# A change to a kernel

A Trainium2 kernel in Tile. Each change is traced through the code before it is run; then its result is given, and at the end why.

## The inputs

From the reference program:

~~~python
D_MODEL = 1024
BATCH = 1
SEQ = 1024
DEPTH = 1
DEC_BATCH = 1
DEC_SEQ = 32
PAST_LEN = 1024
CHUNK = 64
Q_BLOCK = 128
N_HEADS_A = D_MODEL // 256
HEAD_DIM_A = 64
V_DIM_A = 2 * HEAD_DIM_A
QK_WIDTH = N_HEADS_A * 2 * HEAD_DIM_A
WIDTH_A = N_HEADS_A * V_DIM_A
WIDTH_B = D_MODEL - WIDTH_A
A_COLS = 2 * QK_WIDTH + WIDTH_A
IN_COLS = A_COLS + 2 * WIDTH_B
CONV_WIDTH = 31
CONV_PAD = CONV_WIDTH - 1
D_FF = 4 * D_MODEL
N_BUCKETS = 32
MAX_DISTANCE = 128
EPS = 1e-6
NEG_INF = -1e30
kernel_name = 'hymba_diffattn_conformer_stream_step'
_drawn_inputs = setup_inputs
def setup_inputs(seed: int = 0) -> dict:
    key = jax.random.key(seed)
    ks = jax.random.split(key, 24)
    n = jax.random.normal
    f = jnp.float32
    H = N_HEADS_A
    return {
        'x_prompt': n(ks[0], (BATCH, SEQ, D_MODEL), f),
        'x_sample': n(ks[1], (DEC_BATCH, DEC_SEQ, D_MODEL), f),
        'cache_k': n(ks[2], (DEPTH, DEC_BATCH, PAST_LEN, H, 2 * HEAD_DIM_A), f),
        'cache_v': n(ks[3], (DEPTH, DEC_BATCH, PAST_LEN, H, V_DIM_A), f),
        'state_conv': 0.5 * n(ks[4], (DEPTH, DEC_BATCH, CONV_PAD, WIDTH_B), f),
        'rel_bias': 0.5 * n(ks[5], (N_BUCKETS, H), f),
        'ln1_g': 1.0 + 0.05 * n(ks[6], (DEPTH, D_MODEL), f),
        'w_in': n(ks[7], (DEPTH, D_MODEL, IN_COLS), f) * D_MODEL ** -0.5,
        'lambda_q1': 0.1 * n(ks[8], (DEPTH, HEAD_DIM_A), f),
        'lambda_k1': 0.1 * n(ks[9], (DEPTH, HEAD_DIM_A), f),
        'lambda_q2': 0.1 * n(ks[10], (DEPTH, HEAD_DIM_A), f),
        'lambda_k2': 0.1 * n(ks[11], (DEPTH, HEAD_DIM_A), f),
        'subln_g': 1.0 + 0.05 * n(ks[12], (DEPTH, V_DIM_A), f),
        'w_dw': n(ks[13], (DEPTH, CONV_WIDTH, WIDTH_B), f) * CONV_WIDTH ** -0.5,
        'b_dw': 0.02 * n(ks[14], (DEPTH, WIDTH_B), f),
        'conv_ln_g': 1.0 + 0.05 * n(ks[15], (DEPTH, WIDTH_B), f),
        'conv_ln_b': 0.02 * n(ks[16], (DEPTH, WIDTH_B), f),
        'w_out': n(ks[17], (DEPTH, WIDTH_A + WIDTH_B, D_MODEL), f) * (WIDTH_A + WIDTH_B) ** -0.5,
        'ln2_g': 1.0 + 0.05 * n(ks[18], (DEPTH, D_MODEL), f),
        'w_up': n(ks[19], (DEPTH, D_MODEL, D_FF), f) * D_MODEL ** -0.5,
        'w_down': n(ks[20], (DEPTH, D_FF, D_MODEL), f) * D_FF ** -0.5,
        'ln_f_g': 1.0 + 0.05 * n(ks[21], (D_MODEL,), f),
    }
def setup_inputs(seed=0):
    import zlib
    import numpy as np
    out = dict(_drawn_inputs(seed))
    spreads = {}
    factors = {'lambda_k1': 8.0, 'lambda_q2': 8.0, 'b_dw': 4.026, 'conv_ln_b': 7.218}
    for name, (base, spread) in spreads.items():
        noise = np.random.default_rng([zlib.crc32(name.encode()), seed]).standard_normal(out[name].shape)
        drawn = base * np.exp(spread * noise) if base else spread * noise
        out[name] = __import__('jax').numpy.asarray(drawn.astype(out[name].dtype))
    for name, factor in factors.items():
        out[name] = (out[name] * factor).astype(out[name].dtype)
    return out
~~~

## The kernel

This version passes the check below. Parts that the changes do not touch are left out, as marked.

~~~python
from collections import deque
from contextlib import ExitStack
import concourse.bass as bass
import concourse.tile as tile
from concourse import mybir
from concourse._compat import with_exitstack
F32 = mybir.dt.float32
F32R = mybir.dt.float32r
AF = mybir.ActivationFunctionType
ALU = mybir.AluOpType
AX = mybir.AxisListType
P = 128
D = 1024
KC = D // P
NT = 1024
NS = 32
TOK = NT + NS
H = 4
HD = 64
VD = 128
WB = 512
DFF = 4096
CW = 31
PAD = CW - 1
EPS = 1e-6
BIG = 1e30
LAM_INIT = 0.2
GRP = ((0, 384), (384, 384), (768, 288))
TT = [(P * j, P, j // 3, P * (j % 3)) for j in range(8)] + [(NT, NS, 2, 256)]
ORDER, ATT_RATE, CONV_OFF, TAIL_RATE = "a0b1cd23", 4, 3000, 4
OUT_OFF, LN_RATE, LN_AT, TL = 1000, 7, 18, True
C_ID, C_SC, C_M, C_CUT, C_J, C_OH, C_SS, C_END = 0, 128, 192, 194, 0, 128, 512, 640
@with_exitstack
def hybrid_step(ctx: ExitStack, tc: tile.TileContext, t):
    nc = tc.nc
    PS = bass.MemoryType.PSUM
    cp = ctx.enter_context(tc.tile_pool(name="cp", bufs=1))
    act = ctx.enter_context(tc.tile_pool(name="act", bufs=1))
    bigp = ctx.enter_context(tc.tile_pool(name="bigp", bufs=8))
    psS = ctx.enter_context(tc.tile_pool(name="psS", bufs=2, space=PS))
    psM = ctx.enter_context(tc.tile_pool(name="psM", bufs=2, space=PS))
    psT = ctx.enter_context(tc.tile_pool(name="psT", bufs=2, space=PS))
    dram = ctx.enter_context(tc.tile_pool(name="dram", bufs=1, space=bass.MemoryType.DRAM))
    dma = nc.sync.dma_start
    x_p, x_s = t["x_prompt"][0], t["x_sample"][0]
    w_in, w_out = t["w_in"][0], t["w_out"][0]
    w_up, w_down = t["w_up"][0], t["w_down"][0]
    def split(pool, raw, kc, n, eng=None):
        hi = pool.tile([P, kc, n], F32R, tag="whi", name="whi")
        nc.scalar.activation(hi[:], raw, AF.Copy)
        lo = pool.tile([P, kc, n], F32R, tag="wlo", name="wlo")
        (eng or nc.vector).tensor_tensor(lo[:], raw, hi[:].bitcast(F32), ALU.subtract)
        return hi, lo
    def load_block(w, c0, ks=range(KC), eng=None, early=False):
        r = {}
        rp, rt = (tTp, "tT") if early else (rawp, "raw")
        for q in range(0, len(ks), 4):
            kk = ks[q : q + 4]
            n = len(kk)
            raw = rp.tile([P, 4, P], F32, tag=rt, name="raw")
            dma(raw[:, :n], w[P * kk[0] : P * kk[0] + P * n, c0 : c0 + P].rearrange("(c p) n -> p c n", p=P))
            hi, lo = split(wp, raw[:, :n], n, P, eng)
            for c, k in enumerate(kk):
                r[k] = (hi[:, c, :], lo[:, c, :])
        return r
    def load_piece(src):
        kc, n = src.shape[1], src.shape[2]
        raw = wp2.tile([P, kc, n], F32, tag="raw", name="raw", bufs=3)
        dma(raw[:], src)
        return split(wp2, raw[:], kc, n)
    def load_cols(w, c0, n=256, order=(0, 1)):
        r = {}
        for q in order:
            hi, lo = load_piece(w[512 * q : 512 * q + 512, c0 : c0 + n].rearrange("(c p) n -> p c n", p=P))
            for c in range(4):
                r[4 * q + c] = (hi[:, c, :], lo[:, c, :])
        return r
    def products(out, w, ks, cols, xh, xl, k_outer=False):
        seq = [(a, b, k) for a, b in ((0, xh), (0, xl), (1, xh)) for k in ks]
        if k_outer:
            seq.sort(key=lambda e: ks.index(e[2]))
        for i, (a, b, k) in enumerate(seq):
            nc.tensor.matmul(out, w[k][a][:, cols], b[k], start=i == 0, stop=i == len(seq) - 1)
    def out_psum():
        a = psS.tile([P, 2, 512], F32, tag="S", name="pa")
        b = psM.tile([P, 512], F32, tag="mm", name="pb")
        views = [a[:, 0, 0:384], a[:, 1, 0:384], b[:, 0:288]]
        return a[:, :, 0:384], b[:, 0:288], views
    bg = deque()
    def later(fn, off):
        p = tc.cur_priority
        tc.cur_priority = p + off
        fn()
        tc.cur_priority = p
    def tick(n):
        for _ in range(n):
            if bg:
                bg.popleft()()
    cst = cp.tile([P, C_CUT], F32, tag="cst", name="cst")
    mhalf = cp.tile([P, 4], F32, tag="mhalf", name="mhalf")
    ones = cp.tile([P, 1], F32, tag="ones", name="ones")
    nc.gpsimd.memset(mhalf[:], -0.5)
    nc.gpsimd.memset(ones[:], 1.0)
    ident = cst[:, C_ID : C_ID + P]
    def act_tiles(nm):
        hi = [act.tile([P, KC, w], F32R, tag=f"ah{g}", name=f"{nm}h{g}") for g, (_, w) in enumerate(GRP)]
        lo = [act.tile([P, KC, w], F32R, tag=f"al{g}", name=f"{nm}l{g}") for g, (_, w) in enumerate(GRP)]
        return hi, lo
    x2 = [None] * KC
    ph1 = ExitStack()
    accp = ph1.enter_context(tc.tile_pool(name="accp", bufs=4))
    up_ = ph1.enter_context(tc.tile_pool(name="up", bufs=2))
    d0p = ph1.enter_context(tc.tile_pool(name="d0p", bufs=1))
    stp = ph1.enter_context(tc.tile_pool(name="stp", bufs=2))
    ldp = ph1.enter_context(tc.tile_pool(name="ldp", bufs=2))
    tTp = ph1.enter_context(tc.tile_pool(name="tTp", bufs=2))
    rawp = ph1.enter_context(tc.tile_pool(name="rawp", bufs=2))
    wp = ph1.enter_context(tc.tile_pool(name="wp", bufs=4))
    w2 = ph1.enter_context(tc.tile_pool(name="w2", bufs=4))
    w4 = ph1.enter_context(tc.tile_pool(name="w4", bufs=5))
    vp = ph1.enter_context(tc.tile_pool(name="vp", bufs=2))
    sm = ph1.enter_context(tc.tile_pool(name="sm", bufs=4))
    def small_params():
        cs2 = tTp.tile([P, C_END], F32, tag="tT", name="cs2")
        dma(cs2[:], t["cst2"])
        rows = tTp.tile([P, 640], F32, tag="tT", name="rows")
        dma(rows[0:4, 0:P], t["b_dw"].rearrange("o (r p) -> (o r) p", p=P))
# ... lines 128 to 130 left out
        dma(rows[20:21, 0:P], t["subln_g"])
        dma(rows[0:CW, P : P + WB], t["w_dw"][0])
        st = ldp.tile([P, WB], F32, tag="ld", name="st")
        dma(st[0:PAD, :], t["state_conv"][0, 0])
        ps = psT.tile([P, 512], F32, tag="tp", name="pprm")
        nc.tensor.transpose(ps[:, 0:21], rows[0:21, 0:P], ident[0:21, 0:21])
        for c in range(4):
            nc.tensor.transpose(ps[:, 32 + 32 * c : 63 + 32 * c], rows[0:CW, P + P * c : 2 * P + P * c], ident[0:CW, 0:CW])
            nc.tensor.transpose(ps[:, 160 + 32 * c : 190 + 32 * c], st[0:PAD, P * c : P * c + P], ident[0:PAD, 0:PAD])
        pcol = cp.tile([P, 21], F32, tag="pcol", name="pcol")
        nc.vector.tensor_copy(pcol[:], ps[:, 0:21])
        nc.vector.tensor_scalar(pcol[:, 4:12], ps[:, 4:12], 0.5, None, ALU.mult)
        nc.vector.tensor_scalar(pcol[:, 20:21], ps[:, 20:21], 1.0 - LAM_INIT, None, ALU.mult)
        wdw = cp.tile([P, 4, 48], F32, tag="wdw", name="wdw")
        wt = ps[:, 32:160].rearrange("p (c k) -> p c k", c=4)
        nc.vector.tensor_scalar(wdw[:, :, 16:32], wt[:, :, 0:31:2], 0.5, None, ALU.mult)
        nc.vector.tensor_scalar(wdw[:, :, 32:47], wt[:, :, 1:31:2], 0.5, None, ALU.mult)
        nc.vector.tensor_tensor(wdw[:, :, 0:15], wdw[:, :, 16:31], wdw[:, :, 32:47], ALU.add)
        nc.vector.tensor_copy(wdw[:, :, 15:16], wdw[:, :, 31:32])
        st2 = cp.tile([P, 4, 32], F32, tag="st2", name="st2")
        nc.vector.tensor_scalar(
            st2[:, :, 0:PAD], ps[:, 160:288].rearrange("p (c k) -> p c k", c=4)[:, :, 0:PAD], 2.0, None, ALU.mult
        )
        lq = w2.tile([P, 4, HD], F32, tag="w2", name="lq")
        for i, nm in enumerate(("lambda_q1", "lambda_k1", "lambda_q2", "lambda_k2")):
            dma(lq[:, i, :], t[nm].broadcast_to([P, HD]))
        ld = sm.tile([P, 4], F32, tag="ld", name="ld", bufs=1)
# ... lines 158 to 162 left out
        neglam = cp.tile([P, 2], F32, tag="neglam", name="neglam")
        nc.vector.tensor_scalar(ld[:, 0:1], ld[:, 2:3], LAM_INIT, None, ALU.add)
        nc.vector.tensor_tensor(neglam[:, 0:1], ld[:, 3:4], ld[:, 0:1], ALU.subtract)
        nc.vector.scalar_tensor_tensor(
            neglam[:, 1:2], cst[:, C_M + 1 : C_M + 2], neglam[:, 0:1], cst[:, C_M : C_M + 1], ALU.mult, ALU.add
        )
        rb = sm.tile([32, H], F32, tag="rb", name="rb", bufs=1)
        dma(rb[:], t["rel_bias"])
        pb = psT.tile([P, 512], F32, tag="tp", name="pbv")
        nc.tensor.matmul(pb[0:H, 0:384], rb[:], cs2[0:32, C_OH : C_OH + 384], start=True, stop=True)
        bv = w2.tile([H, 384], F32, tag="w2", name="bv")
        nc.vector.tensor_copy(bv[:], pb[0:H, 0:384])
        bvd = dram.tile([H, 384], F32, tag="bvd", name="bvd")
        dma(bvd[:], bv[:])
        hk = w4.tile([P, H, 256], F32, tag="w4", name="hk")
        hs = w2.tile([64, 2, 160], F32, tag="w2", name="hs")
# ... lines 179 to 184 left out
        nbd = dram.tile([H, P, 256], F32, tag="nbd", name="nbd")
        for h2 in range(2):
            pn = psT.tile([P, 512], F32, tag="tp", name="pn")
            nc.tensor.matmul(
                pn[:], cs2[:, C_J : C_J + P], hk[:, 2 * h2 : 2 * h2 + 2, :].rearrange("p h k -> p (h k)"),
                start=True, stop=True,
            )
            nb = w2.tile([P, 2, 256], F32, tag="w2", name="nb")
# ... lines 193 to 195 left out
        pn = psT.tile([P, 512], F32, tag="tp", name="pn2")
        nc.tensor.matmul(
            pn[:, 0:320], cs2[0:64, C_SS : C_SS + P], hs[:].rearrange("p h k -> p (h k)"), start=True, stop=True
        )
        sb = w2.tile([P, 2, 160], F32, tag="w2", name="sb")
        nc.vector.tensor_copy(sb[:].rearrange("p h k -> p (h k)"), pn[:, 0:320])
        sbd = dram.tile([P, 2, 160], F32, tag="sbd", name="sbd")
        dma(sbd[:], sb[:])
        return pcol, wdw, st2, neglam, nbd, sbd
    hTh, hTl = act_tiles("hT")
    hx = [([hTh[g][:, k, :] for k in range(KC)], [hTl[g][:, k, :] for k in range(KC)]) for g in range(3)]
    xts = {}
    def x_load(j):
        c0, n, g, gc = TT[j]
        xts[j] = w4.tile([P, D], F32, tag="w4", name="xt")
        dma(xts[j][:n], x_p[c0 : c0 + n] if n == P else x_s)
    def x_tile(j):
        c0, n, g, gc = TT[j]
        xt = xts[j]
        xn = accp.tile([P, D], F32, tag="acc", name="xn")
        ss = sm.tile([P, 1], F32, tag="ss", name="ss")
        nc.scalar.activation(xn[:n], xt[:n], AF.Square, accum_out=ss[:n])
        rs = sm.tile([P, 1], F32, tag="rs", name="rs")
        nc.vector.tensor_scalar(rs[:n], ss[:n], 1.0 / D, EPS, ALU.mult, ALU.add)
        nc.gpsimd.tensor_tensor(rs[:n], rs[:n], mhalf[:n, 0:1], ALU.pow)
        nc.vector.scalar_tensor_tensor(xn[:n], xt[:n], rs[:n], g1b[:n], ALU.mult, ALU.mult)
        ps = psS.tile([P, 8, P], F32, tag="S", name="pst")
        for k in range(KC):
            nc.tensor.transpose(ps[:, k, :n], xn[:n, P * k : P * k + P], ident[:n, :n])
        nc.scalar.activation(hTh[g][:, :, gc : gc + n], ps[:, :, :n], AF.Copy)
        nc.vector.tensor_tensor(
            hTl[g][:, :, gc : gc + n], ps[:, :, :n], hTh[g][:, :, gc : gc + n].bitcast(F32), ALU.subtract
        )
    acc = [None] * 4
    u2s = [None] * 4
    tT = {}
    kq = {}
    Vh, kns, qbs = {}, {}, {}
    vn = {}
    nbs = {}
    def dense(w, kind, ix, g):
        c0, n = GRP[g]
        pt = psM.tile([P, 512], F32, tag="mm", name="pm")
        ps = pt[:, 0:n]
        products(ps, w, range(KC), slice(0, P), *hx[g])
        if kind == "b":
            if g == 0:
                u2s[ix] = up_.tile([P, 1116], F32, tag="u2", name="u2")
            u2 = u2s[ix]
            m = min(n, NT - c0)
            nc.scalar.activation(u2[:, PAD + c0 : PAD + c0 + m], ps[:, 0:m], AF.Tanh, scale=0.5)
            if m < n:
                nc.scalar.activation(u2[:, 1084:1116], ps[:, m:n], AF.Tanh, scale=0.5)
        elif kind == "a":
            u2 = u2s[ix]
            m = min(n, NT - c0)
            us = u2[:, PAD + c0 : PAD + c0 + m]
            nc.vector.scalar_tensor_tensor(us, us, 1.0, ps[:, 0:m], ALU.add, ALU.mult)
            if m < n:
                us = u2[:, 1084:1116]
                nc.vector.scalar_tensor_tensor(us, us, 1.0, ps[:, m:n], ALU.add, ALU.mult)
        elif kind == "q":
            if g == 0:
                kq["q", ix] = kq_tiles()
                qbs[ix] = vp.tile([P, 2, NS], F32, tag="qb", name="qb", bufs=3)
                nc.gpsimd.memset(qbs[ix][:], 0.0)
            hi, lo = kq["q", ix]
            m = min(n, NT - c0)
            nc.scalar.activation(hi[:, c0 : c0 + m], ps[:, 0:m], AF.Copy, scale=-0.125)
            nc.vector.scalar_tensor_tensor(
                lo[:, c0 : c0 + m], ps[:, 0:m], -0.125, hi[:, c0 : c0 + m].bitcast(F32), ALU.mult, ALU.subtract
            )
            if m < n:
                for h2 in range(2):
                    r = slice(HD * h2, HD * h2 + HD)
                    nc.scalar.activation(qbs[ix][r, h2, :], ps[r, m:n], AF.Copy, scale=-0.125)
        else:
            if g == 0:
                tT[kind, ix] = tTp.tile([P, TOK], F32, tag="tT", name="tT")
            nc.scalar.activation(tT[kind, ix][:, c0 : c0 + n], ps, AF.Copy)
    def natural(src, ps, half):
        for s in range(4):
            c0 = 512 * half + P * s
            nc.tensor.transpose(ps[:, P * s : P * s + P], src[:, c0 : c0 + P], ident)
    def kq_tiles():
        return [bigp.tile([P, TOK], F32R, tag="big", name=nm) for nm in ("kqh", "kql")]
    def kq_split(src):
        hi, lo = kq_tiles()
        nc.scalar.activation(hi[:, 0:NT], src[:, 0:NT], AF.Copy)
        nc.vector.tensor_tensor(lo[:, 0:NT], src[:, 0:NT], hi[:, 0:NT].bitcast(F32), ALU.subtract)
        return hi, lo
    def dense_end(kind, ix):
        if kind == "a":
            u2 = u2s[ix]
            nc.gpsimd.memset(u2[:, 0:PAD], 0.0)
            nc.vector.tensor_copy(u2[:, 1054:1084], st2[:, ix, 0:PAD])
            ps = psM.tile([P, 512], F32, tag="mm", name="pco")
            nc.tensor.transpose(ps[0:PAD, 0:P], u2[:, 1024:1054], ident)
            nc.tensor.transpose(ps[0:PAD, P : 2 * P], u2[:, 1086:1116], ident)
            co = stp.tile([32, 256], F32, tag="st", name="co")
            nc.scalar.activation(co[0:PAD, :], ps[0:PAD, 0 : 2 * P], AF.Copy, scale=0.5)
            dma(t["o_conv_prompt"][0, 0, :, P * ix : P * ix + P], co[0:PAD, 0:P])
            dma(t["o_conv_sample"][0, 0, :, P * ix : P * ix + P], co[0:PAD, P : 2 * P])
            for j in range(49):
                later(lambda: conv_step(ix, j), CONV_OFF)
            if ix == 3:
                for g in range(3):
                    for j in range(3 * g, 3 * g + 3):
                        bg.append(lambda j=j: ln_tile(j))
                    for cb in range(4):
                        bg.append(lambda g=g, cb=cb: ln_back(g, cb))
        elif kind == "k":
            kT = tT.pop(("k", ix))
            kq["k", ix] = kq_split(kT)
            kns[ix] = vp.tile([P, NS], F32, tag="kns", name="kns", bufs=3)
            nc.vector.tensor_copy(kns[ix][:], kT[:, NT:TOK])
            for half in range(2):
                ps = psM.tile([P, 512], F32, tag="mm", name="pk")
                natural(kT, ps, half)
                st = stp.tile([P, 4, P], F32, tag="st", name="stk")
                nc.scalar.activation(st[:].rearrange("p j d -> p (j d)"), ps[:], AF.Copy)
                dma(
                    t["o_k_prompt"][0, 0, 512 * half : 512 * half + 512, ix, :].rearrange("(j p) d -> p j d", p=P),
                    st[:],
                )
            ps = psM.tile([P, 512], F32, tag="mm", name="pk2")
            nc.tensor.transpose(ps[0:NS, 0:P], kT[:, NT:TOK], ident)
            st = stp.tile([P, P], F32, tag="st", name="stk2")
            nc.scalar.activation(st[0:NS, 0:P], ps[0:NS, 0:P], AF.Copy)
            dma(t["o_k_sample"][0, 0, :, ix, :], st[0:NS, 0:P])
        elif kind == "v":
            vT = tT.pop(("v", ix))
            nbs[ix] = vp.tile([P, 256], F32, tag="nb", name="nb")
            dma(nbs[ix][:], nbd[ix])
            Vh[ix] = vp.tile([P, 8, P], F32, tag="V", name="V")
            for half in range(2):
                ps = psM.tile([P, 512], F32, tag="mm", name="pv")
                natural(vT, ps, half)
                nc.scalar.activation(Vh[ix][:, 4 * half : 4 * half + 4, :], ps[:].rearrange("p (j d) -> p j d", j=4), AF.Copy)
            ps = psM.tile([P, 512], F32, tag="mm", name="pv2")
            nc.tensor.transpose(ps[0:NS, 0:P], vT[:, NT:TOK], ident)
            vn[ix] = vp.tile([NS, P], F32, tag="vn", name="vn")
            nc.scalar.activation(vn[ix][:], ps[0:NS, 0:P], AF.Copy)
            dma(t["o_v_prompt"][0, 0, :, ix, :].rearrange("(j p) d -> p j d", p=P), Vh[ix][:])
            dma(t["o_v_sample"][0, 0, :, ix, :], vn[ix][:])
    NY, NE = 543, 558
    d0s = {}
    def conv_step(cb, j):
        u0, u1 = u2s[cb][:, 0:1116:2], u2s[cb][:, 1:1116:2]
        if j == 0:
            acc[cb] = accp.tile([P, 1088], F32, tag="acc", name="acc")
        y0, y1 = acc[cb][:, 0:1086:2], acc[cb][:, 1:1086:2]
        wt = wdw[:, cb, :]
        if j == 0:
            nc.vector.tensor_scalar(y1, u1[:, 0:NY], wt[:, 0:1], pcol[:, cb : cb + 1], ALU.mult, ALU.add)
        elif j < 16:
            nc.vector.scalar_tensor_tensor(y1, u1[:, j : j + NY], wt[:, j : j + 1], y1, ALU.mult, ALU.add)
        elif j == 16:
            d0s[cb] = d0p.tile([P, NE], F32, tag="d0", name="d0")
            nc.vector.tensor_tensor(d0s[cb][:], u0, u1, ALU.subtract)
        elif j < 33:
            i = j - 17
            nc.vector.scalar_tensor_tensor(
                y0, d0s[cb][:, i : i + NY], wt[:, 16 + i : 17 + i], y1 if i == 0 else y0, ALU.mult, ALU.add
            )
        elif j == 33:
            nc.vector.tensor_tensor(u1[:, 0 : NE - 1], u0[:, 1:NE], u1[:, 0 : NE - 1], ALU.subtract)
        else:
            i = j - 34
            nc.vector.scalar_tensor_tensor(
                y1, u1[:, i : i + NY], wt[:, 32 + i : 33 + i], y1, ALU.mult, ALU.add
            )
    yn = {}
    def ln_tile(j):
        c0, n, g, gc = TT[j]
        a0 = c0 if n == P else 1054
        ps = psM.tile([P, 512], F32, tag="mm", name="pln")
        for cb in (3, 2, 1, 0):
            nc.tensor.transpose(ps[:n, P * cb : P * cb + P], acc[cb][:, a0 : a0 + n], ident)
        if j % 2 == 0:
            yn[j // 2] = up_.tile([P, 2, WB], F32, tag="u2", name="yn")
        y = yn[j // 2][:, j % 2, :]
        nc.scalar.activation(y[:n], ps[:n], AF.Copy)
        st = sm.tile([P, 6], F32, tag="st6", name="st6")
        nc.vector.bn_stats(st[:n], y[:n])
        mv = sm.tile([P, 2], F32, tag="mv", name="mv")
        nc.vector.bn_aggr(mv[:n], st[:n])
        rs = sm.tile([P, 2], F32, tag="rsl", name="rsl")
        nc.vector.tensor_scalar(rs[:n, 0:1], mv[:n, 1:2], EPS, None, ALU.add)
        nc.gpsimd.tensor_tensor(rs[:n, 0:1], rs[:n, 0:1], mhalf[:n, 0:1], ALU.pow)
        nc.vector.scalar_tensor_tensor(rs[:n, 1:2], mv[:n, 0:1], -1.0, rs[:n, 0:1], ALU.mult, ALU.mult)
        nc.scalar.activation(y[:n], y[:n], AF.Identity, scale=rs[:n, 0:1], bias=rs[:n, 1:2])
    def ln_back(g, cb):
        c0, w = GRP[g]
        ps = psM.tile([P, 512], F32, tag="mm", name="plb")
        for j in range(3 * g, 3 * g + 3):
            _, n, _, gc = TT[j]
            nc.tensor.transpose(ps[:, gc : gc + n], yn[j // 2][:n, j % 2, P * cb : P * cb + P], ident[:n, :n])
        th = stp.tile([P, 384], F32, tag="st", name="thc")
        gs, bs = pcol[:, 4 + cb : 5 + cb], pcol[:, 8 + cb : 9 + cb]
        nc.scalar.activation(th[:, :w], ps[:, :w], AF.Tanh, scale=gs, bias=bs)
        z2 = acc[cb][:, c0 : c0 + w]
        nc.scalar.activation(z2, ps[:, :w], AF.Identity, scale=gs, bias=bs)
        nc.vector.scalar_tensor_tensor(z2, th[:, :w], 1.0, z2, ALU.add, ALU.mult)
    def to_cat(kc, g, src, c, n):
        hi, lo = cath[g][:, kc, c : c + n], catl[g][:, kc, c : c + n]
        nc.scalar.activation(hi, src, AF.Copy)
        nc.vector.tensor_tensor(lo, src, hi.bitcast(F32), ALU.subtract)
    spilled = {}
    pend = []
    ascr = dram.tile([P, 2, H, TOK], F32, tag="ascr", name="ascr")
    def att_scores(h, i, s0):
# ... lines 408 to 411 left out
        mn = sm.tile([P, 4], F32, tag="mn", name="mn")
        s1 = sm.tile([P, 2], F32, tag="s1", name="s1")
        if i < 4:
            st = psS.tile([P, 2, 512], F32, tag="S", name="ps")
            sc = [st[:, m, 0:nk] for m in range(2)]
        else:
            sc = [psS.tile([P, 1024], F32, tag="S", name="ps")[:, 0:nk] for m in range(2)]
        (kh, kl), (qh, ql) = kq["k", h], kq["q", h]
        for c0 in range(0, nk, 512):
            c1 = min(nk, c0 + 512)
            for n, (a, b) in enumerate(((qh, kh), (qh, kl), (ql, kh))):
                for m in range(2):
                    r = slice(HD * m, HD * m + HD)
                    nc.tensor.matmul(
                        sc[m][:, c0:c1], a[r, P * i : P * i + P], b[r, c0:c1], start=n == 0, stop=n == 2
# ... lines 427 to 430 left out
        for m in range(2):
            if far and i >= 4:
                nc.vector.tensor_reduce(mn[:, m : m + 1], sc[m][:, 0:far], AX.X, ALU.min)
            nc.vector.tensor_tensor_reduce(
                sc[m][:, far:nk], sc[m][:, far:nk], nbv, 1.0, mn[:, m : m + 1] if far else 3e38, ALU.add, ALU.min,
                mn[:, 2 + m : 3 + m],
            )
            if i >= 4 or m == 0:
                pt = w4.tile([P, 1024], F32, tag="w4", name="p")
            p = pt if i >= 4 else pt[:, 512 * m : 512 * m + 512]
            nc.scalar.activation(
                p[:, 0:nk], sc[m], AF.Exp, bias=mn[:, 2 + m : 3 + m], scale=-1.0,
                accum_out=s0 if m == 0 else s1[:, 0:1],
            )
            pm.append(p)
# ... lines 446 to 449 left out
    def att_values(h, i, a, o, ss):
        nb_ = i + 1
        aT = w4.tile([P, 1024], F32, tag="w4", name="aT") if i >= 4 else w2.tile([P, 512], F32, tag="w2", name="aT")
        for j0 in range(0, nb_, 4):
            j1 = min(nb_, j0 + 4)
            ps = psT.tile([P, 512], F32, tag="tp", name="pat")
            for j in range(j0, j1):
                nc.tensor.transpose(ps[:, P * (j - j0) : P * (j - j0) + P], a[:, P * j : P * j + P], ident)
            nc.scalar.activation(aT[:, P * j0 : P * j1], ps[:, 0 : P * (j1 - j0)], AF.Copy)
        po = psT.tile([P, P], F32, tag="tp", name="po")
# ... lines 460 to 463 left out
    def sub_norm(h, g, o, ss, n, nb_, s0, gc):
        rs = sm.tile([P, 3], F32, tag="rsq" if s0 is not None else "rss", name="rsq", bufs=2)
        if s0 is None:
            nc.vector.tensor_scalar(rs[:n, :nb_], ss[:n, :nb_], 1.0 / VD, EPS, ALU.mult, ALU.add)
        else:
            nc.vector.scalar_tensor_tensor(rs[:, :nb_], s0[:, :nb_], EPS, s0[:, :nb_], ALU.mult, ALU.mult)
            nc.vector.scalar_tensor_tensor(rs[:, :nb_], ss[:, :nb_], 1.0 / VD, rs[:, :nb_], ALU.mult, ALU.add)
        nc.gpsimd.tensor_tensor(rs[:n, :nb_], rs[:n, :nb_], mhalf[:n, :nb_], ALU.pow)
        nc.vector.tensor_tensor(
            o[:n, :nb_, :], o[:n, :nb_, :], rs[:n, :nb_].unsqueeze(2).to_broadcast([n, nb_, P]), ALU.mult
        )
        return lambda: sub_norm_out(h, g, o, n, nb_, s0, gc)
    def sub_norm_out(h, g, o, n, nb_, s0, gc):
        ps = psT.tile([P, 512], F32, tag="tp", name="pot")
# ... lines 478 to 483 left out
        for hc, sl, c, m in parts:
            if cath[0] is None:
                hi = w2.tile([P, 384], F32R, tag="w2", name="ahi")[:, 0:m]
                lo = w2.tile([P, 384], F32R, tag="w2", name="alo")[:, 0:m]
# ... lines 488 to 518 left out
    def sample_scores(pr, half, hh):
        ck = t["cache_k"][0, 0]
        if half == 0 and hh == 0:
            ssc[pr] = w4.tile([P, TOK], F32, tag="w4", name="psm")
        if True:
            h = 2 * pr + hh
            kn = ldp.tile([P, 4, P], F32, tag="ld", name="kn")
            dma(kn[:], ck[512 * half : 512 * half + 512, h, :].rearrange("(j p) d -> p j d", p=P))
            pk = psT.tile([P, 512], F32, tag="tp", name="pkc")
            for s in range(4):
                nc.tensor.transpose(pk[:, P * s : P * s + P], kn[:, s, :], ident)
            kc = w2.tile([P, 512], F32, tag="w2", name="kc")
            nc.scalar.activation(kc[:], pk[:], AF.Copy)
            r = slice(64 * hh, 64 * hh + 64)
            ps = psT.tile([P, 512], F32, tag="tp", name="pss")
            nc.tensor.matmul(ps[r, :], qbs[h][:].rearrange("p m q -> p (m q)"), kc[:], start=True, stop=True)
            nc.scalar.activation(ssc[pr][r, 512 * half : 512 * half + 512], ps[r, :], AF.Copy)
    sat = {}
    def sample_softmax(pr):
        p = ssc.pop(pr)
        pn = psT.tile([P, 512], F32, tag="tp", name="psn")
# ... lines 540 to 543 left out
        sb = ldp.tile([P, 160], F32, tag="ld", name="sb")
        dma(sb[:], sbd[:, pr, :])
        mn = sm.tile([P, 1], F32, tag="mns", name="mns", bufs=1)
# ... lines 547 to 549 left out
        s = sm.tile([P, 4], F32, tag="ssm", name="ssm", bufs=1)
        nc.scalar.activation(p[:], p[:], AF.Exp, bias=mn[:, 0:1], scale=-1.0, accum_out=s[:, 0:1])
        nc.vector.reciprocal(s[:, 3:4], s[:, 0:1])
        misc = w2.tile([P, 384], F32, tag="w2", name="misc")
# ... lines 554 to 556 left out
    def sample_combine(pr):
        p, misc, cf = sat[pr]
        pt = psT.tile([P, 512], F32, tag="tp", name="pst2")
        for j in range(8):
            nc.tensor.matmul(pt[:, 64 * j : 64 * j + 64], p[:, P * j : P * j + P], cf, start=True, stop=True)
        aT = w2.tile([P, 512], F32, tag="w2", name="aTs")
        nc.scalar.activation(aT[:], pt[:], AF.Copy)
        sat[pr] = aT, misc
        pt2 = psT.tile([P, 512], F32, tag="tp", name="pst3")
        nc.tensor.matmul(pt2[0:NS, 0:64], p[:, 1024:TOK], cf, start=True, stop=True)
        nc.scalar.activation(misc[0:NS, 64:128], pt2[0:NS, 0:64], AF.Copy)
    sss = {}
    def sample_values(pr, hh):
# ... lines 570 to 573 left out
        if hh == 0:
            sss[pr] = sm.tile([P, 3], F32, tag="sss", name="sss", bufs=1)
        ss = sss[pr]
        if True:
            h = 2 * pr + hh
            po = psT.tile([P, P], F32, tag="tp", name="pso")
            for half in range(2):
                vc = ldp.tile([P, 4, P], F32, tag="ld", name="vc")
                dma(vc[:], cv[512 * half : 512 * half + 512, h, :].rearrange("(j p) d -> p j d", p=P))
                for s_ in range(4):
                    j = 4 * half + s_
                    nc.tensor.matmul(
                        po[0:NS, :], aT[:, 64 * j + 32 * hh : 64 * j + 32 * hh + 32], vc[:, s_, :],
                        start=j == 0, stop=False,
                    )
            nc.tensor.matmul(
                po[0:NS, :], aTn[:, 32 * hh : 32 * hh + 32], vn[h][:], start=False, stop=True
            )
            nc.scalar.activation(o[0:NS, hh, :], po[0:NS, :], AF.Square, accum_out=ss[0:NS, hh : hh + 1])
            nc.scalar.activation(o[0:NS, hh, :], po[0:NS, :], AF.Copy)
        if hh == 1:
            pend.append(sub_norm(2 * pr, 2, o, ss, NS, 2, None, 256))
    xs4 = [None]
    def resid(ob):
        x2[ob] = bigp.tile([P, TOK], F32, tag="big", name="x2")
        xt = tTp.tile([P, 8, P], F32, tag="tT", name="xr")
        cs = slice(P * ob, P * ob + P)
        dma(xt[:], x_p[:, cs].rearrange("(j p) d -> p j d", p=P))
        if ob % 4 == 0:
            xs4[0] = d0p.tile([NS, WB], F32, tag="d0", name="xr2")
            dma(xs4[0][:], x_s[:, P * ob : P * ob + WB])
        xt2 = xs4[0][:, P * (ob % 4) : P * (ob % 4) + P]
        for g, (c0, w) in enumerate(GRP):
            ps = psM.tile([P, 512], F32, tag="mm", name="pxr")
            for j in range(3 * g, 3 * g + 3):
                _, n, _, gc = TT[j]
                nc.tensor.transpose(ps[:, gc : gc + n], xt[:, j, :] if n == P else xt2, ident[:n, :n])
            nc.scalar.activation(x2[ob][:, c0 : c0 + w], ps[:, :w], AF.Copy)
    att, smp = deque(), deque()
    s0s, os_ = {}, {}
    cur = {}
    def scores(h, i):
        g = i // 3
        if i % 3 == 0:
            s0s[h, g] = sm.tile([P, 3], F32, tag="s0", name="s0")
        cur[h, i] = att_scores(h, i, s0s[h, g][:, i % 3 : i % 3 + 1])
    def unit(h, i):
        if i == 0:
            scores(h, 0)
        if i < 7:
            scores(h, i + 1)
        g = i // 3
        if i % 3 == 0:
            os_[h, g] = (
                w2.tile([P, 3, P], F32, tag="w2", name="o"), sm.tile([P, 3], F32, tag="ssq", name="ssq")
            )
        o, ss = os_[h, g]
        att_values(h, i, cur.pop((h, i)), o[:, i % 3, :], ss[:, i % 3 : i % 3 + 1])
        flush()
        if i in (2, 5, 7):
            pend.append(sub_norm(h, g, o, ss, P, i % 3 + 1, s0s[h, g], 0))
    def flush():
        while pend:
            pend.pop(0)()
    def att_tick(n):
        for _ in range(n):
            if att:
                att.popleft()()
            if smp:
                smp.popleft()()
# ... lines 644 to 646 left out
    blocks = []
    for c in ORDER:
        blocks += kvq(int(c)) if c.isdigit() else glu("abcd".index(c))
    cath, catl = [None] * 3, [None] * 3
    x_load(0)
    dma(cst[:], t["cst"])
    g1b = accp.tile([P, D], F32, tag="acc", name="g1b")
    dma(g1b[:], t["ln1_g"].broadcast_to([P, D]))
    x_load(1)
    x_load(2)
    ws = [load_block(w_in, blocks[0][0], eng=nc.gpsimd)]
    x_tile(0)
    x_tile(1)
    x_tile(2)
    ws.append(load_block(w_in, blocks[1][0], eng=nc.gpsimd, early=True))
    for g in range(3):
        if g < 2:
# ... lines 664 to 670 left out
    for n in range(2):
        dense_end(blocks[n][1], blocks[n][2])
    nw = load_block(w_in, blocks[2][0], eng=nc.gpsimd)
    quota = 0.0
    for n in range(2, len(blocks)):
        _, kind, ix = blocks[n]
        w = nw
        if n + 1 < len(blocks):
            nw = load_block(w_in, blocks[n + 1][0], eng=nc.gpsimd)
        quota = min(quota + ATT_RATE, len(att) + 0.99)
        att_tick(int(quota))
        quota -= int(quota)
        for g in range(3):
            dense(w, kind, ix, g)
        dense_end(kind, ix)
        if kind == "v":
            us = [lambda h=ix, i=i: unit(h, i) for i in range(8)]
            att.extend(us)
            if ix % 2:
                pr = ix // 2
                smp.append(lambda pr=pr: sample_softmax(pr))
                smp.append(lambda pr=pr: sample_combine(pr))
                for hh in range(2):
                    smp.append(lambda pr=pr, hh=hh: sample_values(pr, hh))
        if kind == "q" and ix % 2:
            for half in range(2):
                for hh in range(2):
                    smp.append(lambda pr=ix // 2, half=half, hh=hh: sample_scores(pr, half, hh))
        if n >= LN_AT:
            tick(LN_RATE)
    cath, catl = act_tiles("cat")
    cx = [([cath[g][:, k, :] for k in range(KC)], [catl[g][:, k, :] for k in range(KC)]) for g in range(3)]
    for g, (c0, w) in enumerate(GRP):
        for cb in range(4):
            bg.append(lambda cb=cb, g=g, c0=c0, w=w: to_cat(4 + cb, g, acc[cb][:, c0 : c0 + w], 0, w))
    def out_part(ob, w, ks, k_outer=True):
        for g, (c0, n) in enumerate(GRP):
            pt = psM.tile([P, 512], F32, tag="mm", name="pm")
            products(pt[:, 0:n], w, ks, slice(0, P), *cx[g], k_outer=k_outer)
            xs = x2[ob][:, c0 : c0 + n]
            nc.vector.tensor_tensor(xs, pt[:, 0:n], xs, ALU.add)
    while len(att) > 7:
        att_tick(1)
        tick(TAIL_RATE)
    flush()
    from_scratch()
    PARTS = [0, 1], [4, 5, 6, 7], [2, 3]
    def part(i, ob):
        if i == 0:
            resid(ob)
        out_part(ob, load_block(w_out, P * ob, PARTS[i]), PARTS[i])
    for ob in range(4):
        later(lambda: part(0, ob), OUT_OFF)
    filled = False
    while att or smp:
        att_tick(1)
        tick(TAIL_RATE)
        if not bg and not filled:
            filled = True
            for ob in range(4):
                later(lambda: part(1, ob), OUT_OFF)
    flush()
    assert filled
    for ob in range(4):
        part(2, ob)
    ALL = [4, 5, 6, 7, 0, 1, 2, 3]
    for ob in (4, 5):
        resid(ob)
        out_part(ob, load_block(w_out, P * ob, ALL), ALL, False)
    for ob in (6, 7):
        resid(ob)
    ph1.close()
    ph2 = ExitStack()
    tp2 = ph2.enter_context(tc.tile_pool(name="tp2", bufs=2, reuse_waits="tile"))
    wp2 = ph2.enter_context(tc.tile_pool(name="wp2", bufs=4, reuse_waits="tile"))
    fp = ph2.enter_context(tc.tile_pool(name="fp", bufs=4, reuse_waits="tile"))
    ssacc = tp2.tile([P, TOK], F32, tag="r", name="ssacc")
    lnfb = tp2.tile([P, D], F32, tag="lnfb", name="lnfb", bufs=1)
    dma(lnfb[:], t["ln_f_g"].unsqueeze(0).broadcast_to([P, D]))
    korder = [4, 5, 6, 7, 0, 1, 2, 3]
    def square_sum(ob, g):
        c0, w = GRP[g]
        xs = x2[ob][:, c0 : c0 + w]
        if ob == 0:
            nc.scalar.activation(ssacc[:, c0 : c0 + w], xs, AF.Square)
        else:
            sq = tp2.tile([P, 384], F32, tag="hf", name="sq2")
            nc.scalar.activation(sq[:, :w], xs, AF.Square)
            nc.vector.tensor_tensor(ssacc[:, c0 : c0 + w], ssacc[:, c0 : c0 + w], sq[:, :w], ALU.add)
    def wout_evict(ob, g, ps):
        c0, w = GRP[g]
        xs = x2[ob][:, c0 : c0 + w]
        nc.vector.tensor_tensor(xs, ps, xs, ALU.add)
        square_sum(ob, g)
    h2h, h2l = [None] * 3, [None] * 3
    def norm2(g):
        c0, w = GRP[g]
        ps = psT.tile([P, 512], F32, tag="tp", name="pn2")
        for b in range(3):
            n = min(P, w - P * b)
            nc.tensor.matmul(ps[:n, b : b + 1], ssacc[:, c0 + P * b : c0 + P * b + n], ones[:], start=True, stop=True)
        rs = tp2.tile([P, 4], F32, tag="rs2", name="rs2")
        for sl, n in ((slice(0, 3), P),) if w == 384 else ((slice(0, 2), P), (slice(2, 3), NS)):
            nc.vector.tensor_scalar(rs[:n, sl], ps[:n, sl], 1.0 / D, EPS, ALU.mult, ALU.add)
            nc.gpsimd.tensor_tensor(rs[:n, sl], rs[:n, sl], mhalf[:n, sl], ALU.pow)
        pr = psT.tile([P, 512], F32, tag="tp", name="prs")
        for b in range(3):
            n = min(P, w - P * b)
            nc.tensor.matmul(
                pr[:, P * b : P * b + n], rs[:n, b : b + 1].to_broadcast([n, P]), ident[:n, :n], start=True, stop=True
            )
        h2h[g] = act.tile([P, KC, w], F32R, tag=f"ah{g}", name=f"h2h{g}")
        h2l[g] = act.tile([P, KC, w], F32R, tag=f"al{g}", name=f"h2l{g}")
        for k in range(KC):
            hf = tp2.tile([P, 384], F32, tag="hf", name="hf")
            nc.vector.scalar_tensor_tensor(
                hf[:, :w], x2[k][:, c0 : c0 + w], pcol[:, 12 + k : 13 + k], pr[:, :w], ALU.mult, ALU.mult
            )
            nc.scalar.activation(h2h[g][:, k, :], hf[:, :w], AF.Copy)
            nc.vector.tensor_tensor(h2l[g][:, k, :], hf[:, :w], h2h[g][:, k, :].bitcast(F32), ALU.subtract)
    for g in range(3):
        for ob in range(6):
            square_sum(ob, g)
    wl = load_cols(w_out, 768, order=(1, 0))
    wu = None
    for g in range(3):
        for ob in (6, 7):
            ps = psM.tile([P, 512], F32, tag="mm", name="pw")
            v = ps[:, 0 : GRP[g][1]]
            products(v, wl, korder, slice(P * (ob % 2), P * (ob % 2) + P), *cx[g])
            wout_evict(ob, g, v)
        norm2(g)
    hx2 = [([h2h[g][:, k, :] for k in range(KC)], [h2l[g][:, k, :] for k in range(KC)]) for g in range(3)]
    NFG = DFF // 256
    def load_down(fg):
        r = {}
        for half in range(2):
            hi, lo = load_piece(
                w_down[256 * fg : 256 * fg + 256, 512 * half : 512 * half + 512].rearrange("(c p) n -> p c n", p=P)
            )
            for db in range(4):
                r[4 * half + db] = {
                    c: (hi[:, c, P * db : P * db + P], lo[:, c, P * db : P * db + P]) for c in range(2)
                }
        return r
    def up(fg, w):
        fh, fl = [], []
        if fg == 0:
            pre = [out_psum() for cc in range(2)]
            for g in range(3):
                for cc in range(2):
                    products(pre[cc][2][g], w, range(KC), slice(P * cc, P * cc + P), *hx2[g])
        for cc in range(2):
            a, b, v = pre[cc] if fg == 0 else out_psum()
            for g in range(3) if fg else ():
                products(v[g], w, range(KC), slice(P * cc, P * cc + P), *hx2[g])
            r = tp2.tile([P, TOK], F32, tag="r", name="r")
            nc.scalar.activation(r[:, 0:768].rearrange("p (b n) -> p b n", b=2), a, AF.Relu)
            nc.scalar.activation(r[:, 768:TOK], b, AF.Relu)
            nc.vector.tensor_tensor(r[:], r[:], r[:], ALU.mult)
            hi = fp.tile([P, TOK], F32R, tag="fh", name="fh")
            lo = fp.tile([P, TOK], F32R, tag="fl", name="fl")
# ... lines 833 to 836 left out
        return [([f[:, c0 : c0 + n] for f in fh], [f[:, c0 : c0 + n] for f in fl]) for c0, n in GRP]
    full = slice(0, P)
    def down(fg, w, fx):
        for db in range(8):
            a, b, v = out_psum()
            for g in range(3):
                products(v[g], w[db], range(2), full, *fx[g])
            xs = x2[db][:, 0:768].rearrange("p (b n) -> p b n", b=2)
            nc.vector.tensor_tensor(xs, a, xs, ALU.add)
            nc.vector.tensor_tensor(x2[db][:, 768:TOK], b, x2[db][:, 768:TOK], ALU.add)
    wu = load_cols(w_up, 0)
    fx = up(0, wu)
    wd = load_down(0)
    for fg in range(1, NFG):
        wu = load_cols(w_up, 256 * fg)
        fxn = up(fg, wu)
        wdn = load_down(fg)
        down(fg - 1, wd, fx)
        fx, wd = fxn, wdn
    def final(j):
        c0, n, g, gc = TT[j]
        ps = psS.tile([P, 8, P], F32, tag="S", name="pf")
        for k in range(KC):
            nc.tensor.transpose(ps[:n, k, :], x2[k][:, c0 : c0 + n], ident)
        pf = ps[:n].rearrange("p k d -> p (k d)")
        y = tp2.tile([P, TOK], F32, tag="r", name="y")
        ss = tp2.tile([P, 1], F32, tag="ssf", name="ssf")
# ... lines 864 to 868 left out
    for g in range(3):
        c0, wd_ = GRP[g]
        for db in range(8):
            ps = psM.tile([P, 512], F32, tag="mm", name="pd")
# ... lines 873 to 878 left out
_INS = ["x_prompt", "x_sample", "cache_k", "cache_v", "state_conv", "rel_bias", "ln1_g", "w_in",
        "lambda_q1", "lambda_k1", "lambda_q2", "lambda_k2", "subln_g", "w_dw", "b_dw", "conv_ln_g",
        "conv_ln_b", "w_out", "ln2_g", "w_up", "w_down", "ln_f_g"]
_OUTS = [
# ... lines 883 to 886 left out
def _bucket(rel):
    n = abs(rel)
    if n < 8:
        b = n
    else:
        b = 8 + sum(n >= s for s in (12, 16, 23, 32, 46, 64, 91))
    return b + (16 if rel > 0 else 0)
# ... lines 894 to 910 left out
def kernel(**inputs):
# ... lines 912 to 918 left out
    for name in _INS:
        a = _np.ascontiguousarray(inputs[name])
        arrays[f"in_{name}"] = a
        t[name] = nc.dram_tensor(f"in_{name}", a.shape, _mybir.dt.from_np(a.dtype), kind="ExternalInput").ap()
    for name, a in _constants().items():
        arrays[f"in_{name}"] = a
        t[name] = nc.dram_tensor(f"in_{name}", a.shape, F32, kind="ExternalInput").ap()
    for name, shape in _OUTS:
        t[name] = nc.dram_tensor(name, shape, F32, kind="ExternalOutput").ap()
# ... lines 928 to 932 left out
~~~

## The check

Each version is built for the chip and then run in the instruction-level simulator with its race detector on. The run must end, and the outputs must be finite and agree with the reference within bounds. A version can fail by a data race, a semaphore race, a deadlock, NaN or inf, wrong values, a read of memory that it has not written, or a refusal by the build. The simulator fills memory that was never written with NaN and refuses most reads of bytes that still belong to an earlier tile. Tile gives a tile its slot at its first write; tiles of one tag take their slots in the order in which the code first writes them, while other ready work may be reordered; a deadlock over slots is found when the kernel is built. The race detector takes semaphore waits and drains, with what follows from them, as order. Queue order serves between TensorE's matmuls and transposes, except in the row-tile case below; on another engine it does not order a compute instruction's write after an earlier compute instruction's read, whatever the distance. It also counts as data races, when nothing orders them, two engines on one PSUM bank and 32-partition quadrant, reads included; two matmuls from different row tiles of one tiling mode into one bank and quadrant; and two Pool instructions in which different Q7 cores both read or both write the same 16 partitions, the cores being counted from each operand's start partition. A wait on an engine's compute instruction covers its earlier compute instructions. Most reads of SBUF or PSUM bytes last written under another tensor's name are refused, padding included.

## Change 1, to the kernel above

~~~diff
--- before.py
+++ after.py
@@ -27,8 +27,8 @@
 LAM_INIT = 0.2
 GRP = ((0, 384), (384, 384), (768, 288))
 TT = [(P * j, P, j // 3, P * (j % 3)) for j in range(8)] + [(NT, NS, 2, 256)]
-ORDER, ATT_RATE, CONV_OFF, TAIL_RATE = "a0b1cd23", 4, 3000, 4
-OUT_OFF, LN_RATE, LN_AT, TL = 1000, 7, 18, True
+ORDER, ATT_RATE, CONV_OFF, TAIL_RATE = "a0b1cd23", 3, 3000, 3
+OUT_OFF, LN_RATE, LN_AT, TL = 1000, 2, 54, True
 C_ID, C_SC, C_M, C_CUT, C_J, C_OH, C_SS, C_END = 0, 128, 192, 194, 0, 128, 512, 640
 @with_exitstack
 def hybrid_step(ctx: ExitStack, tc: tile.TileContext, t):
@@ -108,17 +108,17 @@
         return hi, lo
     x2 = [None] * KC
     ph1 = ExitStack()
-    accp = ph1.enter_context(tc.tile_pool(name="accp", bufs=4))
+    accp = ph1.enter_context(tc.tile_pool(name="accp", bufs=1))
     up_ = ph1.enter_context(tc.tile_pool(name="up", bufs=2))
+    w4 = ph1.enter_context(tc.tile_pool(name="w4", bufs=5))
+    w2 = ph1.enter_context(tc.tile_pool(name="w2", bufs=4))
+    vp = ph1.enter_context(tc.tile_pool(name="vp", bufs=2))
+    ldp = ph1.enter_context(tc.tile_pool(name="ldp", bufs=2))
+    stp = ph1.enter_context(tc.tile_pool(name="stp", bufs=2))
     d0p = ph1.enter_context(tc.tile_pool(name="d0p", bufs=1))
-    stp = ph1.enter_context(tc.tile_pool(name="stp", bufs=2))
-    ldp = ph1.enter_context(tc.tile_pool(name="ldp", bufs=2))
     tTp = ph1.enter_context(tc.tile_pool(name="tTp", bufs=2))
     rawp = ph1.enter_context(tc.tile_pool(name="rawp", bufs=2))
     wp = ph1.enter_context(tc.tile_pool(name="wp", bufs=4))
-    w2 = ph1.enter_context(tc.tile_pool(name="w2", bufs=4))
-    w4 = ph1.enter_context(tc.tile_pool(name="w4", bufs=5))
-    vp = ph1.enter_context(tc.tile_pool(name="vp", bufs=2))
     sm = ph1.enter_context(tc.tile_pool(name="sm", bufs=4))
     def small_params():
         cs2 = tTp.tile([P, C_END], F32, tag="tT", name="cs2")
@@ -212,7 +212,7 @@
     def x_tile(j):
         c0, n, g, gc = TT[j]
         xt = xts[j]
-        xn = accp.tile([P, D], F32, tag="acc", name="xn")
+        xn = ac[:, j % 3, 0:D]
         ss = sm.tile([P, 1], F32, tag="ss", name="ss")
         nc.scalar.activation(xn[:n], xt[:n], AF.Square, accum_out=ss[:n])
         rs = sm.tile([P, 1], F32, tag="rs", name="rs")
@@ -226,7 +226,6 @@
         nc.vector.tensor_tensor(
             hTl[g][:, :, gc : gc + n], ps[:, :, :n], hTh[g][:, :, gc : gc + n].bitcast(F32), ALU.subtract
         )
-    acc = [None] * 4
     u2s = [None] * 4
     tT = {}
     kq = {}
@@ -302,6 +301,7 @@
                 for g in range(3):
                     for j in range(3 * g, 3 * g + 3):
                         bg.append(lambda j=j: ln_tile(j))
+                for g in range(3):
                     for cb in range(4):
                         bg.append(lambda g=g, cb=cb: ln_back(g, cb))
         elif kind == "k":
@@ -342,8 +342,6 @@
     d0s = {}
     def conv_step(cb, j):
         u0, u1 = u2s[cb][:, 0:1116:2], u2s[cb][:, 1:1116:2]
-        if j == 0:
-            acc[cb] = accp.tile([P, 1088], F32, tag="acc", name="acc")
         y0, y1 = acc[cb][:, 0:1086:2], acc[cb][:, 1:1086:2]
         wt = wdw[:, cb, :]
         if j == 0:
@@ -369,12 +367,11 @@
     def ln_tile(j):
         c0, n, g, gc = TT[j]
         a0 = c0 if n == P else 1054
-        ps = psM.tile([P, 512], F32, tag="mm", name="pln")
+        ps = psM.tile([P, 4, P], F32, tag="mm", name="pln")
         for cb in (3, 2, 1, 0):
-            nc.tensor.transpose(ps[:n, P * cb : P * cb + P], acc[cb][:, a0 : a0 + n], ident)
-        if j % 2 == 0:
-            yn[j // 2] = up_.tile([P, 2, WB], F32, tag="u2", name="yn")
-        y = yn[j // 2][:, j % 2, :]
+            nc.tensor.transpose(ps[:n, cb, :], acc[cb][:, a0 : a0 + n], ident)
+        yn[j] = ac[:, :, c0 : c0 + P] if n == P else up_.tile([P, 4, P], F32, tag="u2", name="yn")
+        y = yn[j]
         nc.scalar.activation(y[:n], ps[:n], AF.Copy)
         st = sm.tile([P, 6], F32, tag="st6", name="st6")
         nc.vector.bn_stats(st[:n], y[:n])
@@ -390,7 +387,7 @@
         ps = psM.tile([P, 512], F32, tag="mm", name="plb")
         for j in range(3 * g, 3 * g + 3):
             _, n, _, gc = TT[j]
-            nc.tensor.transpose(ps[:, gc : gc + n], yn[j // 2][:n, j % 2, P * cb : P * cb + P], ident[:n, :n])
+            nc.tensor.transpose(ps[:, gc : gc + n], yn[j][:n, cb, :], ident[:n, :n])
         th = stp.tile([P, 384], F32, tag="st", name="thc")
         gs, bs = pcol[:, 4 + cb : 5 + cb], pcol[:, 8 + cb : 9 + cb]
         nc.scalar.activation(th[:, :w], ps[:, :w], AF.Tanh, scale=gs, bias=bs)
@@ -650,7 +647,9 @@
     cath, catl = [None] * 3, [None] * 3
     x_load(0)
     dma(cst[:], t["cst"])
-    g1b = accp.tile([P, D], F32, tag="acc", name="g1b")
+    ac = accp.tile([P, 4, 1088], F32, tag="acc", name="ac")
+    acc = [ac[:, cb, :] for cb in range(4)]
+    g1b = ac[:, 3, 0:D]
     dma(g1b[:], t["ln1_g"].broadcast_to([P, D]))
     x_load(1)
     x_load(2)
@@ -682,6 +681,8 @@
         quota -= int(quota)
         for g in range(3):
             dense(w, kind, ix, g)
+            if 3 * n + g >= LN_AT:
+                tick(LN_RATE)
         dense_end(kind, ix)
         if kind == "v":
             us = [lambda h=ix, i=i: unit(h, i) for i in range(8)]
@@ -696,8 +697,6 @@
             for half in range(2):
                 for hh in range(2):
                     smp.append(lambda pr=ix // 2, half=half, hh=hh: sample_scores(pr, half, hh))
-        if n >= LN_AT:
-            tick(LN_RATE)
     cath, catl = act_tiles("cat")
     cx = [([cath[g][:, k, :] for k in range(KC)], [catl[g][:, k, :] for k in range(KC)]) for g in range(3)]
     for g, (c0, w) in enumerate(GRP):
@@ -733,11 +732,7 @@
     assert filled
     for ob in range(4):
         part(2, ob)
-    ALL = [4, 5, 6, 7, 0, 1, 2, 3]
-    for ob in (4, 5):
-        resid(ob)
-        out_part(ob, load_block(w_out, P * ob, ALL), ALL, False)
-    for ob in (6, 7):
+    for ob in range(4, KC):
         resid(ob)
     ph1.close()
     ph2 = ExitStack()
@@ -754,7 +749,7 @@
         if ob == 0:
             nc.scalar.activation(ssacc[:, c0 : c0 + w], xs, AF.Square)
         else:
-            sq = tp2.tile([P, 384], F32, tag="hf", name="sq2")
+            sq = tp2.tile([P, 384], F32, tag="sq", name="sq2")
             nc.scalar.activation(sq[:, :w], xs, AF.Square)
             nc.vector.tensor_tensor(ssacc[:, c0 : c0 + w], ssacc[:, c0 : c0 + w], sq[:, :w], ALU.add)
     def wout_evict(ob, g, ps):
@@ -789,15 +784,15 @@
             nc.scalar.activation(h2h[g][:, k, :], hf[:, :w], AF.Copy)
             nc.vector.tensor_tensor(h2l[g][:, k, :], hf[:, :w], h2h[g][:, k, :].bitcast(F32), ALU.subtract)
     for g in range(3):
-        for ob in range(6):
+        for ob in range(4):
             square_sum(ob, g)
-    wl = load_cols(w_out, 768, order=(1, 0))
+    wl = [load_cols(w_out, 512, order=(1, 0)), load_cols(w_out, 768, order=(1, 0))]
     wu = None
     for g in range(3):
-        for ob in (6, 7):
+        for ob in range(4, KC):
             ps = psM.tile([P, 512], F32, tag="mm", name="pw")
             v = ps[:, 0 : GRP[g][1]]
-            products(v, wl, korder, slice(P * (ob % 2), P * (ob % 2) + P), *cx[g])
+            products(v, wl[(ob - 4) // 2], korder, slice(P * (ob % 2), P * (ob % 2) + P), *cx[g])
             wout_evict(ob, g, v)
         norm2(g)
     hx2 = [([h2h[g][:, k, :] for k in range(KC)], [h2l[g][:, k, :] for k in range(KC)]) for g in range(3)]
~~~

### Trace

**Step 1. The diff in order.**
- Constants: `ATT_RATE` and `TAIL_RATE` 4 to 3, `LN_RATE` 7 to 2, `LN_AT` 18 to 54.
- `accp` goes from 4 slots to 1, and the ph1 pools are listed in another order.
- `x_tile`: `xn` becomes `ac[:, j % 3, 0:D]`. `acc = [None] * 4` goes.
- `dense_end`: every `ln_tile` is queued before any `ln_back`.
- `conv_step`: the per-block tile allocation goes.
- `ln_tile`/`ln_back`: `yn[j]` is now a slice of `ac`, except for j=8 (tag `u2`), and `pln` is `[P, 4, P]`.
- Main: `ac` is `[P, 4, 1088]`, `acc` holds views of it, and `g1b` is `ac[:, 3, 0:D]`.
- `tick` moves inside the g loop.
- Tail: ob 4 and 5 move to ph2. `wl` is a list of two loads, `sq2` gets tag `sq`, and `square_sum` runs ahead for ob 0..3 only.

**Step 2. Space.** The old accp held 4 × 4352 = 17408 B, and the new tile is 4·1088·4 = 17408 B, so ph1 does not grow. In ph2, tag `sq` adds 2 × 1536 = 3072 B. The sum is:
- act 67584, bigp 33792, cp about 2272.
- tp2 8448 + 4096 + 3072 + 3072 + about 128.
- wp2 32768 + 12288, fp 33792.

That is about 201312 B against about 208 KiB usable by the Trainium skill's SBUF page. It fits.

**Step 3. Do `xn`, `g1b` and the conv output collide in `ac`?** `g1b` fills row 3, columns 0..1023. `xn` uses rows 0, 1, 2, 0, 1, 2 and so on, never row 3. The first conv write comes from `dense_end(blocks[n]...)`, which follows the `for g in range(3)` loop. Lines 664 to 670 of that loop are left out, but over the three values of g the `hx[g]` users there need all nine `x_tile` results, so the `x_tile` calls stand earlier in the code than that conv write. A conv write to row 0 over `xn` is a write after PE reads inside one Tile tile, and Tile tracks that by access. `y1` and `y0` cover columns 0..1085 and are written before any read. Only 1086 and 1087 stay unwritten, and the highest column read is 1054+32−1 = 1085. Closed.

**Step 4. Does the in-place normalisation destroy data still needed?**
- `ln_tile(0)` transposes columns 0..127 of all four rows into `ps`, then writes `ac[:, :, 0:128]`. The source was already consumed through `ps`.
- `ln_tile(4)` does the same with 512..639.
- `ln_tile(8)` reads 1054..1085. `yn[8]` sits in a `u2` tile, so it writes nothing in `ac`.

`ln_back(0, cb)` transposes `ac[:, cb, 0:384]` into `ps`, then `z2` overwrites the same row and columns; other rows keep their `yn`. `ln_back(2, cb)` writes 768..1055, which touches columns 1054 and 1055 that `ln_tile(8)` reads. The split loop `for g in range(3):` puts all nine `ln_tile` calls first, and Tile adds the write-after-read wait. Values survive.

**Step 5. Shapes and operands.** `ps[:n]` is [n, 4, 128] and `y[:n]` is [n, 4, 128] with steps 1088 and 1; the activations match in shape. `ps` is 2 KiB, one bank. `yn[j][:n, cb, :]` is [n, 128] with unit step, a legal matmul operand. `bn_stats(st[:n], y[:n])` now gets a two-level free pattern of 4 × 128 = 512 elements, where it had 512 flat ones. One instruction streaming 512 elements gives the same six statistics, with the same element parity since each run is even. The Trainium skill does not say whether the instruction accepts such a pattern; this remains a residual risk, not a finding.

**Step 6. Slots of `u2`.** Two slots serve a, b, c, d, then `yn[8]`. The c tile is last used by conv steps written before d's end, so `yn[8]` waits on earlier code only. No cycle.

**Step 7. Queue arithmetic: does `assert filled` hold?** The order `a0b1cd23` gives 20 blocks, with d ending at n=13. bg gets 9 + 12 = 21 entries. Ticks with 3n+g ≥ 54 are n=18 and 19, six ticks of 2 = 12, leaving 9. The 12 `to_cat` entries make 21.

Attention: head 2 joins after n=16. n=17 takes 3 (quota 3.99), n=18 takes 3, n=19 takes min(3.99, 2.99), so 2. Head 3 then leaves `att` at 8. The first while loop runs once, leaving bg at 18. The second has 7 units, and 3 ticks each empty bg at its sixth trip. `filled` becomes true there, before the loop ends. All `to_cat` calls precede `part(1, ob)`.

**Step 8. Does the changed pairing of `att` and `smp` exhaust w2 or w4?** `kvq` is left out; units need q and k, and are queued at v, so v comes last.

Heads 0 and 1 still finish as 3, 3, 2 within their gaps, before head 2's k and q ask for slots in the eight-slot `big` tag. V and vn (two slots) likewise find heads 0 and 1 released.

For pr=1 the samples start earlier. If the order is k, q, v, softmax joins unit(3,2). At unit(3,3) w2 then holds misc, the pending o, aT and the new o, which is four of four. If q comes first, misc, aTs, the pending o and aT fill four at unit(3,3). The new o is written from `po`, after the matmuls that read aT, so it can take aT's slot. w4 peaks at psm, a, two p and aT, five of five. No deadlock is shown.

**Step 9. The tail.** `wl[0]` covers columns 512..767 and `wl[1]` 768..1023. `wl[(ob - 4) // 2]` with `ob % 2` gives ob 4 → 0/0, 5 → 0/128, 6 → 1/0, 7 → 1/128. The four pieces fill whi and wlo exactly (bufs=4); `load_cols(w_up, 0)` follows their last reader in code. `resid(4..7)` fills x2, and `wout_evict` adds the product to x2 and the square of the updated x2 to `ssacc`, once each. Obs 0..3 were squared ahead, and ob 0 initialises `ssacc`. `norm2(g)` replaces `cath[g]` after its four products. Sums are complete.

**Step 10. Reordered pools.** Reordering alters addresses, and with them which ph1 tiles each ph2 tile waits for. ph2 takes over ph1 bytes with tile waits, and `ac` ends with `to_cat`, earlier code. `sq` is written before it is read.

**Step 11. Weighing.** No step ended in a failure. The riskiest new access is `yn[j]` written over the conv output in `ac`. It is closed by the transposes into `ps` and by queuing every `ln_tile` ahead of `ln_back`. What remains is the strided `bn_stats` input and tight w2 slots. The forecast is a pass.

Verdict before the run: it passes the check (chance of passing: 82 in 100).

### Result

The version passed the check.

## Why change 1 passed

A near version deadlocked:

~~~text
DeadlockException: Deadlock detected!
Tile qb_3619 (needed by I-3620, InstMemset from kernel.py::260) is waiting for a slot of tag 'qb' (without tag= or offset=, a tile's tag is its name) of pool 'vp' (bufs=3); all of that tag's slots are held by qb_1720, qb_3006, qb_799.
Tile xn_144 (needed by I-146, InstActivation from kernel.py::217) is waiting for a slot of tag 'acc' of pool 'accp' (bufs=1); all of that tag's slots are held by ac_126.
Tile xt_250 (needed by I-251, InstDMACopy from kernel.py::211) is waiting for a slot of tag 'w4' of pool 'w4' (bufs=5); all of that tag's slots are held by xt_123, xt_128, xt_130, xt_210, xt_230.
[cut]
~~~

From that version to this one:

~~~diff
--- before.py
+++ after.py
@@ -29,5 +29,5 @@
 TT = [(P * j, P, j // 3, P * (j % 3)) for j in range(8)] + [(NT, NS, 2, 256)]
 ORDER, ATT_RATE, CONV_OFF, TAIL_RATE = "a0b1cd23", 3, 3000, 3
-OUT_OFF, LN_RATE, LN_AT, TL = 1000, 7, 18, True
+OUT_OFF, LN_RATE, LN_AT, TL = 1000, 2, 54, True
 C_ID, C_SC, C_M, C_CUT, C_J, C_OH, C_SS, C_END = 0, 128, 192, 194, 0, 128, 512, 640
 @with_exitstack
@@ -213,5 +213,5 @@
         c0, n, g, gc = TT[j]
         xt = xts[j]
-        xn = accp.tile([P, D], F32, tag="acc", name="xn")
+        xn = ac[:, j % 3, 0:D]
         ss = sm.tile([P, 1], F32, tag="ss", name="ss")
         nc.scalar.activation(xn[:n], xt[:n], AF.Square, accum_out=ss[:n])
@@ -302,4 +302,5 @@
                     for j in range(3 * g, 3 * g + 3):
                         bg.append(lambda j=j: ln_tile(j))
+                for g in range(3):
                     for cb in range(4):
                         bg.append(lambda g=g, cb=cb: ln_back(g, cb))
@@ -681,4 +682,6 @@
         for g in range(3):
             dense(w, kind, ix, g)
+            if 3 * n + g >= LN_AT:
+                tick(LN_RATE)
         dense_end(kind, ix)
         if kind == "v":
@@ -695,6 +698,4 @@
                 for hh in range(2):
                     smp.append(lambda pr=ix // 2, half=half, hh=hh: sample_scores(pr, half, hh))
-        if n >= LN_AT:
-            tick(LN_RATE)
     cath, catl = act_tiles("cat")
     cx = [([cath[g][:, k, :] for k in range(KC)], [catl[g][:, k, :] for k in range(KC)]) for g in range(3)]
~~~

The riskiest place is `accp`, now `bufs=1`. `ac` takes its only slot with the `g1b` DMA and keeps it until its last access: conv outputs, `ln_tile`, `ln_back` and `to_cat` all use views of it. The conv outputs come from `hT`, which `x_tile` makes from `xn`. So `xn` must not ask for a second `acc` tile. In this version `xn = ac[:, j % 3, 0:D]` asks for none: it uses rows 0 to 2, while `g1b` is row 3.

The near version still had `xn = accp.tile([P, D], F32, tag="acc", name="xn")`. Its message says so: `xn_144` waits for a slot of `acc` (bufs=1), held by `ac_126`. `ac` cannot be released before its later users, and these wait on `xn`: a cycle. The `xt_250` wait follows, since the `xt` tiles wait for `x_tile`; the `qb_3619` wait is likely downstream too. The message names the pair for `acc`.

The rule comes from the message and the Tile slot rule: a tag holds at most `bufs` live tiles, and a tile keeps its slot until all its accessors are done. The old kernel made the same `xn` request, but `bufs=4` and separate tiles for `g1b`, `xn` and each `acc[cb]` protected it.

On a chip. No chip run of this version is shown, and a pass in the simulator leaves that open.

The trace in hindsight. The forecast was right. Step 3 comes nearest to the decisive point: it sets out `xn` in rows 0 to 2 and `g1b` in row 3, but it asks only about overlapping bytes, never about a second request on the one `acc` slot. Step 11 is false in crediting "queuing every `ln_tile` ahead of `ln_back`": the old order already put `ln_tile(8)` before `ln_back(2, cb)`, and earlier `ln_back` calls touch only columns already transposed, so values did not need it. The other numbers recount, among them 201312 B, 21 queue entries and the sixth trip. Steps 3, 7 and 8 partly rest on left-out lines. The pass settles the `bn_stats` pattern in the simulator and the w2 slots at the build.

To carry over. When several tiles of one tag are merged into a single long-lived tile and the pool is cut to `bufs=1`, check that every other user of that tag that is needed while the merged tile is live has become a view of the merged tile or taken another tag, above all those whose results the merged tile's later accesses need.
